# A change to a kernel

A Trainium2 kernel in raw Bass. Each change is traced through the code before it is run; then its result is given, and at the end why.

## The inputs

From the reference program:

~~~python
D_MODEL = 2048
BATCH = 1
SEQ = 128
DEPTH = 1
DEC_BATCH = 1
DEC_SEQ = 512
PAST_LEN = 128
GRID_W = 64
RET_HEADS = 8
RET_DK = 128
RET_DV = 128
D_RET = RET_HEADS * RET_DV
HG_HEADS = 8
HG_DK = 128
HG_DV = 128
D_HG = HG_HEADS * HG_DV
D_MIX = D_RET + D_HG
N_IN_PARTS = 9
D_IN = N_IN_PARTS * 1024
CHUNK = 64
ROPE_BASE = 10000.0
EPS = 1e-6
kernel_name = 'bidir_retention_hgrn2_hybrid_step'
F32 = jnp.float32
_drawn_inputs = setup_inputs
def setup_inputs(seed: int = 0) -> dict:
    key = jax.random.key(seed)
    ks = jax.random.split(key, 20)
    nrm = jax.random.normal
    state_ret_shape = (DEC_BATCH, DEPTH, RET_HEADS, RET_DK, RET_DV)
    state_hg_shape = (DEC_BATCH, DEPTH, HG_HEADS, HG_DK, HG_DV)
    base_decay = jnp.log(2.0 ** (-5.0 - jnp.arange(RET_HEADS, dtype=F32)))
    return {
        'x_prompt': nrm(ks[0], (BATCH, SEQ, D_MODEL), F32),
        'x_sample': nrm(ks[1], (DEC_BATCH, DEC_SEQ, D_MODEL), F32),
        'state_ret_fwd': nrm(ks[2], state_ret_shape, F32),
        'state_ret_bwd': nrm(ks[3], state_ret_shape, F32),
        'state_hgrn_fwd': nrm(ks[4], state_hg_shape, F32),
        'state_hgrn_bwd': nrm(ks[5], state_hg_shape, F32),
        'c': nrm(ks[6], (DEC_BATCH, D_MODEL), F32),
        'c_ctx': nrm(ks[7], (D_MODEL,), F32),
        'norm_w': 1.0 + 0.02 * nrm(ks[8], (DEPTH, D_MODEL), F32),
        'w_ada': 0.5 * D_MODEL ** -0.5 * nrm(ks[9], (DEPTH, D_MODEL, 3 * D_MODEL), F32),
        'b_ada': 0.02 * nrm(ks[10], (DEPTH, 3 * D_MODEL), F32),
        'w_in': D_MODEL ** -0.5 * nrm(ks[11], (DEPTH, D_MODEL, D_IN), F32),
        'ret_decay': base_decay[None, None, :] + 0.1 * nrm(ks[12], (DEPTH, 2, RET_HEADS), F32),
        'hg_lower_bounds': 0.1 * nrm(ks[13], (2, DEPTH + 1, D_HG), F32),
        'hg_norm_w': 1.0 + 0.02 * nrm(ks[14], (DEPTH, HG_DV), F32),
        'w_out': D_MIX ** -0.5 * nrm(ks[15], (DEPTH, D_MIX, D_MODEL), F32),
        'final_norm_w': 1.0 + 0.02 * nrm(ks[16], (D_MODEL,), F32),
    }
def setup_inputs(seed=0):
    import zlib
    import numpy as np
    out = dict(_drawn_inputs(seed))
    spreads = {}
    factors = {'state_hgrn_fwd': 5.947, 'state_hgrn_bwd': 6.983, 'hg_norm_w': 8.0, 'final_norm_w': 2.905}
    for name, (base, spread) in spreads.items():
        noise = np.random.default_rng([zlib.crc32(name.encode()), seed]).standard_normal(out[name].shape)
        drawn = base * np.exp(spread * noise) if base else spread * noise
        out[name] = __import__('jax').numpy.asarray(drawn.astype(out[name].dtype))
    for name, factor in factors.items():
        out[name] = (out[name] * factor).astype(out[name].dtype)
    return out
~~~

## The kernel

This version passes the check below. Parts that the changes do not touch are left out, as marked.

~~~python
from contextlib import ExitStack
import concourse.bass as bass
from concourse import mybir
P = 128
D_MODEL = 2048
KT = D_MODEL // P
CTX, LAT = 128, 512
T = CTX + LAT
TILES = T // P
HALF = T // 2
HEADS = 8
PARTS = 9
HEAD_COLS = HEADS * P
CHUNKS = 2 * PARTS
KC = KT // 2
CHUNK_COLS = KC * P
# ... lines 17 to 27 stand in the diff
EPS = 1e-6
# ... lines 29 to 32 left out
I32 = mybir.dt.int32
# ... lines 34 to 48 stand in the diff
    ctx = ExitStack()
    with ctx:
        def sb(name, shape, dt=F32):
            return ctx.enter_context(nc.sbuf_tensor(name, shape, dt))
        class Signal:
            def __init__(self, name, each=1):
                self.sem, self.each = ctx.enter_context(nc.semaphore(name)), each
            def at(self, h, k=None):
                return self.each * h + (self.each if k is None else k)
        def due(signal, h, k=None):
            value = signal.at(h, k)
            return not isinstance(value, int) or value > 0
        con = sb("con", [P, NCONST])
# ... lines 62 to 68 left out
        ps = ctx.enter_context(nc.psum_tensor("ps", [P, 8, 512], F32))
        mod_dram = nc.dram_tensor("mod_scratch", (GROUPS, 3 * D_MODEL), F32).ap()
        gate_dram = nc.dram_tensor("gate_scratch", (2, D_MODEL), F32).ap()
# ... lines 72 to 122 left out
        x_in = area[:, X0:X0 + TILES * D_MODEL].rearrange("p (t n) -> p t n", t=TILES)
# ... lines 124 to 133 left out
        STAGES = 9
        o_raw = area[:, RET0:RET0 + STAGES * T].rearrange("p (s n) -> p s n", s=STAGES)
        gates = area[:, RET0:RET0 + 2 * D_MODEL].rearrange("p (s n) -> p s n", s=2)
        fnw = area[:, RET0 + 2 * D_MODEL:RET0 + 3 * D_MODEL]
        assert RET0 + 3 * D_MODEL <= RET1 and RET0 + STAGES * T <= RET1
        x_res = area[:, HG0:HG0 + TILES * D_MODEL].rearrange("p (t n) -> p t n", t=TILES)
# ... lines 140 to 157 left out
        ssq4 = sc(TILES * OUT_BLOCKS).rearrange("p (t n) -> p t n", t=TILES)
        ssq_out, var_o, rstd_o, newt_o = sc(TILES), sc(TILES), sc(TILES), sc(TILES)
        dec = sc(2 * TILES).rearrange("p (s t) -> p s t", s=2)
# ... lines 161 to 167 stand in the diff
        cs_ready = Signal("cs_ready")
# ... lines 169 to 171 left out
        a_landed = [Signal(f"a_landed{j}", 16) for j in range(WCHUNKS)]
        a_hi, a_lo, a_used = Signal("a_hi", KT), Signal("a_lo", KT), Signal("a_used", KT)
# ... lines 174 to 180 stand in the diff
        wt_hi, wt_lo, wt_used = Signal("wt_hi", CHUNKS), Signal("wt_lo", CHUNKS), Signal("wt_used", CHUNKS)
# ... lines 182 to 188 left out
        r_sq, r_state, r_rms, r_out = Signal("r_sq"), Signal("r_state"), Signal("r_rms", 2), Signal("r_out", 2)
        pe_rswap, pe_rtok, pe_rs = Signal("pe_rswap"), Signal("pe_rtok"), Signal("pe_rs", 5)
        pe_ro, pe_rss = Signal("pe_ro"), Signal("pe_rss")
        r_S0, r_stored, r_state_stored = Signal("r_S0", 32), Signal("r_stored", 16), Signal("r_state_stored", 32)
# ... lines 193 to 206 left out
        o_landed = [Signal(f"o_landed{j}", 16) for j in range(STAGES)]
# ... lines 208 to 216 stand in the diff
        w_in_v = w_in[0].rearrange("(p k) n -> p k n", k=KT)
# ... lines 218 to 224 left out
        def tiles(ap):
            return ap.rearrange("p (t n) -> p t n", n=P)
# ... lines 227 to 239 stand in the diff
            def load_ada(nb, j, gate):
                if gate:
                    if due(a_lo, nb - 1, WK * (j + 1)):
                        sp.wait_ge(a_lo.sem, a_lo.at(nb - 1, WK * (j + 1)))
                sp.dma_start(ada_raw[:, j, :].rearrange("p (k n) -> p k n", k=WK),
                             w_ada_v[:, j * WK:(j + 1) * WK, bass.ds(nb * WIDE, WIDE)]).then_inc(a_landed[j].sem, 16)
            def ada_block(nb):
                for j in range(WCHUNKS):
                    load_ada(nb, j, not isinstance(nb, int) or nb > 0)
            sp.dma_start(c_raw[:, 0, :], c_ctx.rearrange("(p k) -> p k", k=KT)).then_inc(c_in.sem, 16)
            sp.dma_start(c_raw[:, 1, :], c[0].rearrange("(p k) -> p k", k=KT)).then_inc(c_in.sem, 16)
            ada_block(0)
            sp.dma_start(lgr, ret_decay.rearrange("l s h -> l (s h)").broadcast_to([P, 2 * HEADS])).then_inc(small_in.sem, 16)
            sp.dma_start(lb_in, hg_lower.rearrange("s l (h d) -> (s l h) d", d=P)).then_inc(small_in.sem, 16)
# ... lines 254 to 260 stand in the diff
                ada_block(nb)
            with sp.Fori(4, ADA_BLOCKS) as nb:
                ada_block(nb)
            def load(h, n):
# ... lines 265 to 273 left out
                i, half = n // 2, n % 2
# ... lines 275 to 277 left out
            def store_states(h, new_f, new_b, buf, ready, stored):
                sp.wait_ge(ready.sem, ready.at(h))
# ... lines 280 to 285 stand in the diff
                    sp.dma_start(mod_cols[:, :, 2, :], mod_dram[:, 2 * D_MODEL:3 * D_MODEL].rearrange("g (p k) -> p g k", k=KT)
                                 ).then_inc(gate_in.sem, 16)
                if n == 10 and prev is None:
                    sp.wait_ge(gate_steps.sem, gate_steps.at(1))
                    sp.dma_start(gate_dram.rearrange("w (p k) -> p w k", k=KT), gate_cols).then_inc(gate_stored.sem, 16)
# ... lines 291 to 318 left out
            last = HEADS - 1
            items(4, None, last)
            items(6, None, last)
            def load_o(kt):
                if kt >= STAGES:
                    if due(o_lo, kt - STAGES):
                        sp.wait_ge(o_lo.sem, o_lo.at(kt - STAGES))
                if kt < HEADS:
                    sp.wait_ge(r_stored.sem, r_stored.at(kt))
                else:
                    if due(h_stored, kt - HEADS):
# ... lines 330 to 336 stand in the diff
                    if due(d_lo, 0, m - 1):
                        sp.wait_ge(d_lo.sem, d_lo.at(0, m - 1))
                sp.dma_start(raw[:, m % 2, :].rearrange("p (k n) -> p k n", k=WK),
# ... lines 340 to 347 stand in the diff
            for m in range(3, 3 + (2 * HEADS - 1 - STAGES) // 2):
                load_o(STAGES + 2 * (m - 3))
                load_o(STAGES + 2 * (m - 3) + 1)
                load_w_out(m)
# ... lines 352 to 370 stand in the diff
            sp.wait_ge(r_state_stored.sem, r_state_stored.at(last))
            sp.wait_ge(h_state_stored.sem, h_state_stored.at(last))
        @block.scalar
        def _(act):
# ... lines 375 to 377 left out
            def ada_block(nb, extra=None):
                for j in range(WCHUNKS):
                    act.wait_ge(a_landed[j].sem, a_landed[j].at(nb))
                    for kk in range(WK):
                        if not (isinstance(nb, int) and nb == 0 and j < 2):
                            if due(a_used, nb, WK * (j - 2) + kk + 1):
                                act.wait_ge(a_used.sem, a_used.at(nb, WK * (j - 2) + kk + 1))
                        w = slice(kk * WIDE, (kk + 1) * WIDE)
                        act.activation(w_hi[:, j % 2, w], ada_raw[:, j, w], ACT.Copy).then_inc(a_hi.sem, 1)
                    if extra is not None:
                        extra(j)
# ... lines 389 to 391 left out
            def stores(nb):
                def extra(j):
                    if j == 4:
                        store_row(nb - 1, (nb - 1) % 2)
                return extra
# ... lines 397 to 406 left out
            for t in range(TILES):
# ... lines 408 to 410 left out
                act.activation(junk_in, x_in[:, t, :], ACT.Square, accum_out=ssq[:, t:t + 1]).then_inc(x_sq.sem, 1)
            def with_rstd(j):
                stores(1)(j)
                if j == 1:
                    act.wait_ge(rstd_steps.sem, rstd_steps.at(0, 1))
# ... lines 416 to 433 stand in the diff
            def with_modulation(nb):
                def extra(j):
                    stores(nb)(j)
                    if nb == ADA_INPUT and j == 7:
                        for b in range(2):
                            if due(a_store[b], ADA_INPUT // 2 - 1):
                                act.wait_ge(a_store[b].sem, a_store[b].at(ADA_INPUT // 2 - 1))
# ... lines 441 to 454 stand in the diff
                    def extra(j):
                        if j == 4:
                            store_row(nb - 1, 1 - b)
                    ada_block(nb, extra)
            for nb in range(ADA_INPUT, ADA_BLOCKS):
                ada_block(nb, with_modulation(nb))
            store_row(ADA_BLOCKS - 1, 1)
            def high_context(half):
                ks = slice(half * KC, (half + 1) * KC)
                act.wait_ge(a_used.sem, a_used.at(ADA_BLOCKS - 1))
                act.activation(hT_hi[:, ks, 0:P], x_in[:, 0, :].rearrange("p (n k) -> p k n", k=KT)[:, ks, :],
                               ACT.Copy).then_inc(ctx_hi.sem, 1)
# ... lines 467 to 479 left out
            def items(n, h, prev):
# ... lines 481 to 549 left out
                if n == 12 or n == 14:
# ... lines 551 to 554 left out
                    act.activation(halves(F[:, s, :]), proj(5 + s), ACT.Exp, scale=-1.0).then_inc(h_ez.sem, 1)
                if n == 16:
                    projected(h, 7)
                    if due(pe_htok, h - 1):
# ... lines 559 to 564 stand in the diff
                        act.wait_ge(h_silu.sem, h_silu.at(h - 1))
                    for s in range(2):
                        col = bass.ds(s * HEADS + h, 1)
                        i = act.activation(rqd[:, s, :], rel[:, REL - LAT:REL], ACT.Exp, bias=dbias[:, col],
                                           scale=(lg if s == 0 else nlg)[:, col])
# ... lines 570 to 606 left out
            last = HEADS - 1
            items(CHUNKS - 1, last, None)
            def split_o(kt):
# ... lines 610 to 617 left out
                act.activation(hT_hi[:, kt, :], src, ACT.Copy).then_inc(o_hi.sem, 1)
            def split_w(m):
                act.wait_ge(d_landed[m % 2].sem, d_landed[m % 2].at(m // 2))
                if m >= 2:
                    if due(d_used, 0, m - 1):
                        act.wait_ge(d_used.sem, d_used.at(0, m - 1))
# ... lines 624 to 631 stand in the diff
            split_o(2 * HEADS - 1)
            def square(m):
                nb, t = m // TILES, evac_order(m // TILES)[m % TILES]
                act.wait_ge(d_ev.sem, d_ev.at(0, m + 1))
                if m:
# ... lines 637 to 653 stand in the diff
            v.memset(eps_col, EPS)
            def newton(out, x, tmp, step):
                step(v.tensor_tensor(tmp, out, out, ALU.mult))
                step(v.tensor_tensor(tmp, tmp, x, ALU.mult))
                step(v.tensor_scalar(tmp, tmp, -0.5, 1.5, ALU.mult, ALU.add))
                step(v.tensor_tensor(out, out, tmp, ALU.mult))
# ... lines 660 to 674 left out
            def ada_block(nb, extra=None):
                for j in range(WCHUNKS):
                    for kk in range(WK):
                        dve.wait_ge(a_hi.sem, a_hi.at(nb, WK * j + kk + 1))
                        w = slice(kk * WIDE, (kk + 1) * WIDE)
                        v.tensor_tensor(w_lo[:, j % 2, w], ada_raw[:, j, w], w_hi[:, j % 2, w].bitcast(F32),
                                        ALU.subtract).then_inc(a_lo.sem, 1)
                    if extra is not None:
                        extra(j)
# ... lines 684 to 737 left out
            def rows(nb):
                def extra(j):
                    if j == 1:
                        mod_block((nb - 1) // 2, (nb - 1) % 2)
                return extra
            def mod_step(i, count=[0]):
                count[0] += 1
# ... lines 745 to 751 stand in the diff
            def low_context(half):
                ks = slice(half * KC, (half + 1) * KC)
                dve.wait_ge(ctx_hi.sem, ctx_hi.at(0, half + 1))
                v.tensor_tensor(hT_lo[:, ks, 0:P], x_in[:, 0, :].rearrange("p (n k) -> p k n", k=KT)[:, ks, :],
                                hT_hi[:, ks, 0:P].bitcast(F32), ALU.subtract).then_inc(ctx_lo.sem, 1)
            def with_modulation(nb):
                def extra(j):
                    rows(nb)(j)
                    if nb == ADA_INPUT + 1 and j == 1:
                        dve.wait_ge(mods_in.sem, mods_in.at(1))
                        mod_step(v.tensor_tensor(mods, mod_cols[:, 0:2, 0:2, :], mod_cols[:, 2:4, 0:2, :], ALU.add))
                        mod_step(v.tensor_tensor(mods, mods, bias_cols[:, 0:2, :].unsqueeze(1).broadcast_to([P, 2, 2, KT]), ALU.add))
                        for w in range(2):
# ... lines 765 to 777 stand in the diff
                    def extra(j):
                        if j == 1:
                            mod_block(pair - 1 + b, 1 - b)
# ... lines 781 to 791 left out
            def items(n, h, prev):
# ... lines 793 to 878 left out
                if n == 9:
                    reciprocal_half(rsg, 1, r_silu)
                    dve.wait_ge(r_silu.sem, r_silu.at(h, 3))
# ... lines 882 to 887 stand in the diff
# ... lines 888 to 891 left out
                    v.tensor_tensor(strip, strip, tmp, ALU.add).then_inc(strip_x.sem, 1)
# ... lines 893 to 961 left out
            last = HEADS - 1
            items(CHUNKS - 1, last, None)
            def split_o(kt):
                dve.wait_ge(o_hi.sem, o_hi.at(kt))
                src = hr if kt == 2 * HEADS - 1 else o_raw[:, kt % STAGES, :]
                v.tensor_tensor(hT_lo[:, kt, :], src, hT_hi[:, kt, :].bitcast(F32), ALU.subtract).then_inc(o_lo.sem, 1)
            def split_w(m):
                dve.wait_ge(d_hi.sem, d_hi.at(0, m + 1))
# ... lines 970 to 987 stand in the diff
                v.tensor_tensor(gated[:, m % 2, :], ps[:, out_bank(nb, t), :],
                                gates[:, 0 if t == 0 else 1, nb * WIDE:(nb + 1) * WIDE], ALU.mult).then_inc(d_gated.sem, 1)
            def add_part(m):
                nb, t = m // TILES, evac_order(m // TILES)[m % TILES]
# ... lines 992 to 1021 stand in the diff
            def items(n, h, prev):
                if prev is not None:
# ... lines 1024 to 1026 left out
                    if 1 <= n <= LEVELS:
                        level = n - 1
                        half = P >> (level + 1)
# ... lines 1030 to 1043 left out
                    if n == LEVELS + 1:
                        if due(pe_level, prev, LEVELS - 1):
                            pool.wait_ge(pe_level.sem, pe_level.at(prev, LEVELS - 1))
                        g.tensor_tensor(XE[:, 1, 1, :], K[:, 0, :], K[:, 1, :], ALU.add).then_inc(la.sem, 1)
# ... lines 1048 to 1053 stand in the diff
                if n == 15:
# ... lines 1055 to 1062 left out
            for k in range(KT):
                pool.wait_ge(h_hi.sem, h_hi.at(k))
                g.tensor_tensor(tiles(hT_lo[:, k, P:T]), x_in[:, 1:TILES, k::KT], tiles(hT_hi[:, k, P:T].bitcast(F32)),
                                ALU.subtract).then_inc(h_lo.sem, 1)
            head(0, None)
            head(1, 0)
            with pool.Fori(2, HEADS) as h:
# ... lines 1070 to 1075 stand in the diff
            pe.wait_ge(cs_ready.sem, cs_ready.at(0))
            def ada_block(nb, b, extra=None):
# ... lines 1078 to 1089 left out
            def transposes(nb):
                def extra(j):
                    k = (nb - 2) * WCHUNKS + j
                    bank = 4 + 2 * (k % 2)
# ... lines 1094 to 1107 stand in the diff
            for nb in range(2, 4):
                ada_block(nb, nb % 2, transposes(nb))
            with pe.Fori(2, ADA_BLOCKS // 2) as pair:
                for b in range(2):
                    ada_block(2 * pair + b, b)
            pe.wait_ge(h_lo.sem, h_lo.at(KT - 1))
            freed = {0: (h_graw, 1, None), 1: (h_v, 1, None), 2: (r_q, 0, None), 3: (r_k, 0, None), 4: (r_v, 0, None),
                     5: (r_silu, 0, 4), 6: (h_q, 0, None), 7: (h_ez, 0, 1), 8: (h_ez, 0, 2)}
            def chunk(h, n):
                i, half = n // 2, n % 2
                if isinstance(h, int) and h == 0 and n < 2:
                    pe.wait_ge(ctx_lo.sem, ctx_lo.at(0, n + 1))
                pe.wait_ge(wt_lo.sem, wt_lo.at(h, n + 1))
                if half == 0:
                    signal, back, k = freed[i]
                    if due(signal, h - back, k):
# ... lines 1124 to 1133 left out
            def stage(n, h, prev):
# ... lines 1135 to 1188 left out
                        mm(ctx_sums(h), ones, hsq[:, 0:P], start=True, stop=True).then_inc(pe_hss.sem, 1)
# ... lines 1190 to 1195 stand in the diff
                        pe.wait_ge(h_rms.sem, h_rms.at(h - 1, 1))
# ... lines 1197 to 1241 left out
            last = HEADS - 1
            def out_tile(nb, j, kk, t):
                m, k = nb * WCHUNKS + j, j * WK + kk
                w = slice(kk * WIDE, (kk + 1) * WIDE)
                out = ps[:, out_bank(nb, t), :]
# ... lines 1247 to 1287 stand in the diff
_STATE = (1, 1, HEADS, P, P)
_OUTS = [(1, CTX, D_MODEL), (1, LAT, D_MODEL), _STATE, _STATE, _STATE, _STATE]
def _constants():
    import numpy as np
    con = np.zeros((P, NCONST), np.float32)
# ... lines 1293 to 1321 left out
    con = _constants()
# ... lines 1323 to 1329 left out
~~~

## The check

Each version is built for the chip and then run in the instruction-level simulator with its race detector on. The run must end, and the outputs must be finite and agree with the reference within bounds. A version can fail by a data race, a semaphore race, a deadlock, NaN or inf, wrong values, a read of memory that it has not written, or a refusal by the build. The simulator fills memory that was never written with NaN and refuses most reads of bytes that still belong to an earlier tile.

## Change 1, to the kernel above

~~~diff
--- before.py
+++ after.py
@@ -17,11 +17,13 @@
 WIDE = 512
 WK = CHUNK_COLS // WIDE
 WCHUNKS = KT // WK
+EARLY = 3
 ADA_BLOCKS = 3 * D_MODEL // WIDE
 ADA_INPUT = 2 * D_MODEL // WIDE
 GROUPS = 4
 GROUP = P // GROUPS
 OUT_BLOCKS = D_MODEL // WIDE
+OUT_CHUNKS = (OUT_BLOCKS + 1) * WCHUNKS
 LEVELS = 7
 PRODUCTS = LEVELS + 1
 DK_SCALE = float(P) ** -0.5
@@ -34,15 +36,16 @@
 ALU = mybir.AluOpType
 ACT = mybir.ActivationFunctionType
 AX_X = mybir.AxisListType.X
-C_IDENT, C_SWAP, C_ONES = 0, P, 2 * P
-C_COS = 3 * P
+C_IDENT, C_POS = 0, P
+NSTART = P + 4
+C_SWAP, C_ONES = NSTART, NSTART + P
+C_COS = C_ONES + P
 C_SIN = C_COS + LAT
 C_REL = C_SIN + LAT
 REL = LAT + LAT - P
 C_MASK = C_REL + REL
 C_RESET = C_MASK + LEVELS * P
-C_POS = C_RESET + T
-NCONST = C_POS + 4
+NCONST = C_RESET + T
 def layer(nc, x_prompt, x_sample, s_ret_f, s_ret_b, s_hg_f, s_hg_b, c, c_ctx, norm_w, w_ada, b_ada,
           w_in, ret_decay, hg_lower, hg_norm_w, w_out, final_norm_w, consts,
           y_prompt, y_sample, n_ret_f, n_ret_b, n_hg_f, n_hg_b):
@@ -161,7 +164,7 @@
         eps_col = sc(1)
         lgu2 = sc(2 * HEADS)
         c_in, small_in = Signal("c_in", 16), Signal("small_in", 16)
-        x_landed = Signal("x_landed", 16)
+        con_start, x_landed = Signal("con_start", 16), Signal("x_landed", 16)
         c_steps, c_exp = Signal("c_steps"), Signal("c_exp")
         lg_steps, lg_act = Signal("lg_steps"), Signal("lg_act")
         lb_pe = Signal("lb_pe")
@@ -174,7 +177,7 @@
         a_row, a_store = Signal("a_row"), [Signal(f"a_store{j}", 16) for j in range(2)]
         mods_in, mod_steps = Signal("mods_in", 16), Signal("mod_steps")
         gate_in, gate_steps, gate_stored = Signal("gate_in", 16), Signal("gate_steps"), Signal("gate_stored", 16)
-        x_tr, x_evac = Signal("x_tr"), Signal("x_evac")
+        x_tr, x_evac = Signal("x_tr"), [Signal("x_evac_act"), Signal("x_evac_dve")]
         h_mod, h_hi, h_lo = Signal("h_mod"), Signal("h_hi"), Signal("h_lo")
         ctx_hi, ctx_lo = Signal("ctx_hi", 2), Signal("ctx_lo", 2)
         landed = [Signal(f"landed{j}", 16 * CHUNKS // 3) for j in range(3)]
@@ -208,9 +211,12 @@
         o_hi, o_lo = Signal("o_hi"), Signal("o_lo")
         d_landed = [Signal(f"d_landed{j}", 16) for j in range(2)]
         d_hi, d_lo, d_used = Signal("d_hi", WCHUNKS), Signal("d_lo", WCHUNKS), Signal("d_used", WCHUNKS)
-        gates_in, res_in = Signal("gates_in", 16), Signal("res_in", 16)
+        res_in = [Signal(f"res_in{nb}", 4 * 16) for nb in range(OUT_BLOCKS)]
+        fnw_in, weighted = Signal("fnw_in", 16), Signal("weighted", (OUT_BLOCKS - 1) * TILES)
         d_gated, d_ev, d_sq = Signal("d_gated", TILES), Signal("d_ev", TILES), Signal("d_sq", TILES)
-        fin_steps, fin_act, y_ready, y_stored = Signal("fin_steps"), Signal("fin_act"), Signal("y_ready"), Signal("y_stored", 16)
+        d_tile = Signal("d_tile")
+        fin_steps, fin_act = Signal("fin_steps", 6), Signal("fin_act", 2)
+        y_left, y_right, y_stored = [Signal("y_left_dve"), Signal("y_left_act")], Signal("y_right"), Signal("y_stored", 16)
         con_in = Signal("con_in", 16)
         A, BB, C, DD = 4, 5, 6, 7
         w_ada_v = w_ada[0].rearrange("(p k) n -> p k n", k=KT)
@@ -227,13 +233,18 @@
         def blocks(ap, level):
             return ap.rearrange("p (b n) -> p b n", n=P >> level)
         def evac_order(nb):
-            return [0, 1, 2, 3, 4] if nb % 2 == 0 else [3, 4, 0, 1, 2]
+            return [3, 4, 0, 1, 2] if nb == 1 else [0, 1, 2, 3, 4]
         def out_bank(nb, t):
             return ((0, 1, 2, 3, BB), (A, C, DD, 0, 1))[nb % 2][t]
         def ctx_scores(h, level):
             return ps[:, BB if h is not None or level == 0 else DD, 0:P]
         def ctx_sums(h):
             return ps[:, BB, 0:P] if h is not None else ps[:, DD, P:2 * P]
+        def split_at(n):
+            return {1: (0,), 2: (1,)}.get(n, (n - 2,) if 4 <= n < 2 + WCHUNKS else ())
+        def modulated_at(chunk):
+            first, last = (2 * (chunk - 1)) // 3, (2 * chunk) // 3
+            return range(max(first, 0), min(last, KT)) if chunk >= 2 else range(0)
         block = ctx.enter_context(nc.Block())
         @block.sync
         def _(sp):
@@ -254,7 +265,7 @@
             sp.dma_start(nw, norm_w[0].rearrange("(p k) -> p k", k=KT)).then_inc(small_in.sem, 16)
             sp.dma_start(hnw, hg_norm_w.rearrange("l p -> p l")).then_inc(small_in.sem, 16)
             sp.dma_start(bias_cols, b_ada[0].rearrange("(s p k) -> p s k", s=3, k=KT)).then_inc(small_in.sem, 16)
-            sp.dma_start(con[:, :], consts).then_inc(con_in.sem, 16)
+            sp.dma_start(con[:, 0:NSTART], consts[:, 0:NSTART]).then_inc(con_start.sem, 16)
             sp.dma_start(x_in[:, 0, :], x_prompt[0]).then_inc(x_landed.sem, 16)
             sp.dma_start(x_in[:, 1:TILES, :], x_sample[0].rearrange("(t p) n -> p t n", p=P)).then_inc(x_landed.sem, 16)
             for nb in range(1, 4):
@@ -280,6 +291,8 @@
                 for s, new in enumerate((new_f, new_b)):
                     sp.dma_start(new[0, 0, bass.ds(h, 1)].rearrange("h d v -> (h d) v"), buf[:, s, :]).then_inc(stored.sem, 16)
             def items(n, h, prev):
+                if n == 2 and prev is None:
+                    sp.dma_start(con[:, NSTART:NCONST], consts[:, NSTART:NCONST]).then_inc(con_in.sem, 16)
                 if n == 3 and prev is None:
                     for b in range(2):
                         sp.wait_ge(a_store[b].sem, a_store[b].at(ADA_BLOCKS // 2 - 1))
@@ -330,7 +343,7 @@
                         sp.wait_ge(h_stored.sem, h_stored.at(kt - HEADS))
                 sp.dma_start(o_raw[:, kt % STAGES, :], o_dram[kt]).then_inc(o_landed[kt % STAGES].sem, 16)
             def load_w_out(m):
-                nb, j = m // WCHUNKS, m % WCHUNKS
+                nb, j = min(m // WCHUNKS, OUT_BLOCKS - 1), m % WCHUNKS
                 if m < 2:
                     sp.wait_ge(wt_lo.sem, wt_lo.at(last))
                 else:
@@ -340,8 +353,11 @@
                              w_out_v[:, j * WK:(j + 1) * WK, nb * WIDE:(nb + 1) * WIDE]).then_inc(d_landed[m % 2].sem, 16)
             load_w_out(0)
             load_w_out(1)
-            sp.wait_ge(r_stored.sem, r_stored.at(last))
             for kt in range(STAGES):
+                if kt == 0:
+                    sp.wait_ge(r_out.sem, r_out.at(last))
+                if kt == STAGES - 1:
+                    sp.wait_ge(r_stored.sem, r_stored.at(last))
                 load_o(kt)
             load_w_out(2)
             items(8, None, last)
@@ -352,19 +368,24 @@
             for m in range(m + 1, WCHUNKS + 2):
                 load_w_out(m)
             sp.wait_ge(h_state_stored.sem, h_state_stored.at(last))
-            for m in range(WCHUNKS + 2, OUT_BLOCKS * WCHUNKS):
+            def load_residual(nb):
+                at = slice(nb * WIDE, (nb + 1) * WIDE)
+                sp.dma_start(x_res[:, 0, at], x_prompt[0, :, at]).then_inc(res_in[nb].sem, 16)
+                sp.dma_start(x_res[:, 1:TILES, at], x_sample[0, :, at].rearrange("(t p) n -> p t n", p=P)).then_inc(res_in[nb].sem, 16)
+                for w in range(2):
+                    sp.dma_start(gates[:, w, at], gate_dram[w:w + 1, at].broadcast_to([P, WIDE])).then_inc(res_in[nb].sem, 16)
+            sp.wait_ge(gate_stored.sem, gate_stored.at(0))
+            sp.wait_ge(o_lo.sem, o_lo.at(2 * HEADS - 1))
+            for m in range(WCHUNKS + 2, OUT_CHUNKS):
+                i = m - WCHUNKS - 2
+                if i % 2 == 0 and i // 2 < OUT_BLOCKS:
+                    load_residual(i // 2)
+                if i == 2 * OUT_BLOCKS:
+                    sp.dma_start(fnw, final_norm_w.rearrange("(l n) -> l n", l=1).broadcast_to([P, D_MODEL])).then_inc(fnw_in.sem, 16)
                 load_w_out(m)
-                if m == WCHUNKS + 2:
-                    sp.wait_ge(o_lo.sem, o_lo.at(2 * HEADS - 1))
-                    sp.dma_start(x_res[:, 0, :], x_prompt[0]).then_inc(res_in.sem, 16)
-                    sp.dma_start(x_res[:, 1:TILES, :], x_sample[0].rearrange("(t p) n -> p t n", p=P)).then_inc(res_in.sem, 16)
-                    sp.wait_ge(gate_stored.sem, gate_stored.at(0))
-                    for w in range(2):
-                        sp.dma_start(gates[:, w, :], gate_dram[w:w + 1, :].broadcast_to([P, D_MODEL])
-                                     ).then_inc(gates_in.sem, 16)
-                    sp.dma_start(fnw, final_norm_w.rearrange("(l n) -> l n", l=1).broadcast_to([P, D_MODEL])).then_inc(gates_in.sem, 16)
             for t in range(TILES):
-                sp.wait_ge(y_ready.sem, y_ready.at(t))
+                sp.wait_ge(y_right.sem, y_right.at(t))
+                sp.wait_ge(y_left[t % 2].sem, y_left[t % 2].at(t // 2))
                 out = y_prompt[0] if t == 0 else y_sample[0, (t - 1) * P:t * P, :]
                 sp.dma_start(out, x_res[:, t, :]).then_inc(y_stored.sem, 16)
             sp.wait_ge(y_stored.sem, y_stored.at(TILES - 1))
@@ -416,18 +437,6 @@
                     act.activation(rstd, var, ACT.Ln).then_inc(rstd_act.sem, 1)
                     act.wait_ge(rstd_act.sem, rstd_act.at(0))
                     act.activation(rstd, rstd, ACT.Exp, scale=-0.5).then_inc(rstd_act.sem, 1)
-            def with_transposes(nb):
-                def extra(j):
-                    stores(nb)(j)
-                    k = (nb - 2) * WCHUNKS + j - 1
-                    if k >= 0:
-                        evacuate_x(k)
-                return extra
-            def evacuate_x(k):
-                bank = 4 + 2 * (k % 2)
-                act.wait_ge(x_tr.sem, x_tr.at(k))
-                act.activation(x_in[:, 1:TILES, k::KT], tiles(ps[:, bank, :]), ACT.Copy)
-                act.activation(x_in[:, 0, k::KT], ps[:, bank + 1, 0:P], ACT.Copy).then_inc(x_evac.sem, 1)
             def high_input(k):
                 act.wait_ge(h_mod.sem, h_mod.at(k))
                 act.activation(tiles(hT_hi[:, k, P:T]), x_in[:, 1:TILES, k::KT], ACT.Copy).then_inc(h_hi.sem, 1)
@@ -441,14 +450,22 @@
                         for s in range(2):
                             act.dma_start(mod_cols[:, :, s, :], mod_dram[:, s * D_MODEL:(s + 1) * D_MODEL].rearrange(
                                 "g (p k) -> p g k", k=KT)).then_inc(mods_in.sem, 16)
-                    k = (nb - ADA_INPUT - 1) * WCHUNKS + j - 3
-                    if 0 <= k < KT:
+                    for k in modulated_at((nb - ADA_INPUT - 1) * WCHUNKS + j - 1):
                         high_input(k)
+                return extra
+            def with_transposes(nb):
+                def extra(j):
+                    stores(nb)(j)
+                    k = (nb - 2) * WCHUNKS + j - 1
+                    if k >= 0 and k % 2 == 0:
+                        bank = 4 + 2 * (k % 2)
+                        act.wait_ge(x_tr.sem, x_tr.at(k))
+                        act.activation(x_in[:, 1:TILES, k::KT], tiles(ps[:, bank, :]), ACT.Copy)
+                        act.activation(x_in[:, 0, k::KT], ps[:, bank + 1, 0:P], ACT.Copy).then_inc(x_evac[0].sem, 1)
                 return extra
             ada_block(1, with_rstd)
             for nb in range(2, 4):
                 ada_block(nb, with_transposes(nb))
-            evacuate_x(KT - 1)
             with act.Fori(2, ADA_INPUT // 2) as pair:
                 for b in range(2):
                     nb = 2 * pair + b
@@ -559,6 +576,8 @@
                         act.wait_ge(pe_htok.sem, pe_htok.at(h - 1))
                     act.activation(halves(hvT), proj(7), ACT.Copy).then_inc(h_v.sem, 1)
                 if n == 13:
+                    if prev is None:
+                        act.wait_ge(con_in.sem, con_in.at(0))
                     act.wait_ge(strip_x.sem, strip_x.at(h, 3))
                     act.activation(strip, strip, ACT.Exp).then_inc(strip_e.sem, 1)
                     if due(h_silu, h - 1):
@@ -624,8 +643,7 @@
                 act.activation(w_hi[:, m % 2, :], raw[:, m % 2, :], ACT.Copy).then_inc(d_hi.sem, 1)
             for n in range(13):
                 items(n, None, last)
-                j = n - 2
-                if 0 <= j < WCHUNKS:
+                for j in split_at(n):
                     for kt in range(WK * j, min(WK * j + WK, 2 * HEADS - 1)):
                         split_o(kt)
                     split_w(j)
@@ -637,17 +655,31 @@
                     act.wait_ge(d_sq.sem, d_sq.at(0, m))
                 act.activation(junk_out, x_res[:, t, nb * WIDE:(nb + 1) * WIDE], ACT.Square,
                                accum_out=ssq4[:, t, nb:nb + 1]).then_inc(d_sq.sem, 1)
-            for m in range(WCHUNKS, OUT_BLOCKS * WCHUNKS):
+            def last_norm(group, tokens):
+                act.wait_ge(fin_steps.sem, fin_steps.at(group, 2))
+                act.activation(rstd_o[:, tokens], var_o[:, tokens], ACT.Ln).then_inc(fin_act.sem, 1)
+                act.wait_ge(fin_act.sem, fin_act.at(group, 1))
+                act.activation(rstd_o[:, tokens], rstd_o[:, tokens], ACT.Exp, scale=-0.5).then_inc(fin_act.sem, 1)
+            def finish_left(t):
+                act.wait_ge(fin_steps.sem, fin_steps.at(0 if t < EARLY else 1))
+                act.wait_ge(weighted.sem, weighted.at(0))
+                x = x_res[:, t, 0:D_MODEL - WIDE]
+                act.activation(x, x, ACT.Copy, scale=rstd_o[:, t:t + 1]).then_inc(y_left[1].sem, 1)
+            for m in range(WCHUNKS, OUT_CHUNKS):
                 nb, j = m // WCHUNKS, m % WCHUNKS
                 split_w(m)
-                if nb and 2 <= j < 2 + TILES:
-                    square((nb - 1) * TILES + j - 2)
-            for t in range(TILES):
+                if nb < OUT_BLOCKS and 3 <= j < 3 + TILES:
+                    square((nb - 1) * TILES + j - 3)
+                if nb == OUT_BLOCKS and 2 <= j < 2 + EARLY:
+                    square((OUT_BLOCKS - 1) * TILES + j - 2)
+                if nb == OUT_BLOCKS and j == 5:
+                    last_norm(0, slice(0, EARLY))
+                if nb == OUT_BLOCKS and j == 7:
+                    finish_left(1)
+            for t in range(EARLY, TILES):
                 square((OUT_BLOCKS - 1) * TILES + t)
-            act.wait_ge(fin_steps.sem, fin_steps.at(0, 2))
-            act.activation(rstd_o, var_o, ACT.Ln).then_inc(fin_act.sem, 1)
-            act.wait_ge(fin_act.sem, fin_act.at(0))
-            act.activation(rstd_o, rstd_o, ACT.Exp, scale=-0.5).then_inc(fin_act.sem, 1)
+            last_norm(1, slice(EARLY, TILES))
+            finish_left(3)
         @block.vector
         def _(dve):
             v = nc.vector
@@ -745,7 +777,7 @@
                 i.then_inc(mod_steps.sem, 1)
                 dve.wait_ge(mod_steps.sem, mod_steps.at(0, count[0]))
             def modulate(k):
-                dve.wait_ge(x_evac.sem, x_evac.at(k))
+                dve.wait_ge(x_evac[k % 2].sem, x_evac[k % 2].at(k // 2))
                 for w, x in ((0, x_in[:, 0, k::KT]), (1, x_in[:, 1:TILES, k::KT])):
                     i = v.tensor_scalar(x, x, mods[:, w, 1, k:k + 1], mods[:, w, 0, k:k + 1], ALU.mult, ALU.add)
                 i.then_inc(h_mod.sem, 1)
@@ -765,13 +797,25 @@
                             i = v.scalar_tensor_tensor(out=mods[:, w, 1, :], in0=mods[:, w, 1, :], scalar=1.0, in1=nw,
                                                        op0=ALU.add, op1=ALU.mult)
                         mod_step(i)
-                    k = (nb - ADA_INPUT - 1) * WCHUNKS + j - 2
-                    if 0 <= k < KT:
+                    for k in modulated_at((nb - ADA_INPUT - 1) * WCHUNKS + j):
                         modulate(k)
+                return extra
+            def odd_input(k):
+                bank = 4 + 2 * (k % 2)
+                dve.wait_ge(x_tr.sem, x_tr.at(k))
+                v.tensor_copy(x_in[:, 1:TILES, k::KT], tiles(ps[:, bank, :]))
+                v.tensor_copy(x_in[:, 0, k::KT], ps[:, bank + 1, 0:P]).then_inc(x_evac[1].sem, 1)
+            def with_transposes(nb):
+                def extra(j):
+                    rows(nb)(j)
+                    k = (nb - 2) * WCHUNKS + j - 1
+                    if k % 2 == 1 and k > 0:
+                        odd_input(k)
                 return extra
             ada_block(1, block_1)
             for nb in range(2, 4):
-                ada_block(nb, rows(nb))
+                ada_block(nb, with_transposes(nb))
+            odd_input(KT - 1)
             with dve.Fori(2, ADA_INPUT // 2) as pair:
                 for b in range(2):
                     nb = 2 * pair + b
@@ -882,6 +926,8 @@
                     v.tensor_tensor(halves(rsg), halves(rsg), proj(3), ALU.mult).then_inc(r_silu.sem, 1)
                 if n == 12:
                     tmp = sT[:, 0:REL]
+                    if prev is None:
+                        dve.wait_ge(con_in.sem, con_in.at(0))
                     if due(r_sT, h - 1):
                         dve.wait_ge(r_sT.sem, r_sT.at(h - 1))
                     if due(pe_rss, h - 1):
@@ -970,18 +1016,24 @@
                 v.tensor_tensor(w_lo[:, m % 2, :], raw[:, m % 2, :], w_hi[:, m % 2, :].bitcast(F32), ALU.subtract).then_inc(d_lo.sem, 1)
             for n in range(13):
                 items(n, None, last)
-                j = n - 2
-                if 0 <= j < WCHUNKS:
+                for j in split_at(n):
                     for kt in range(WK * j, min(WK * j + WK, 2 * HEADS - 1)):
                         split_o(kt)
                     split_w(j)
             split_o(2 * HEADS - 1)
             def gate_part(m):
                 nb, t = m // TILES, evac_order(m // TILES)[m % TILES]
-                dve.wait_ge(d_used.sem, d_used.at(nb))
-                if m == 0:
-                    dve.wait_ge(gates_in.sem, gates_in.at(2))
-                    dve.wait_ge(res_in.sem, res_in.at(1))
+                if nb < OUT_BLOCKS - 1:
+                    dve.wait_ge(d_used.sem, d_used.at(nb))
+                elif t < EARLY:
+                    dve.wait_ge(d_used.sem, d_used.at(nb))
+                elif t < TILES - 1:
+                    if due(d_tile, t - EARLY):
+                        dve.wait_ge(d_tile.sem, d_tile.at(t - EARLY))
+                else:
+                    dve.wait_ge(d_used.sem, d_used.at(nb + 1))
+                if m % TILES == 0:
+                    dve.wait_ge(res_in[nb].sem, res_in[nb].at(0))
                 if m >= 2:
                     if due(d_ev, 0, m - 1):
                         dve.wait_ge(d_ev.sem, d_ev.at(0, m - 1))
@@ -992,30 +1044,58 @@
                 dve.wait_ge(d_gated.sem, d_gated.at(0, m + 1))
                 x = x_res[:, t, nb * WIDE:(nb + 1) * WIDE]
                 v.tensor_tensor(x, x, gated[:, m % 2, :], ALU.add).then_inc(d_ev.sem, 1)
-            def finish_block(nb):
-                for m in range(nb * TILES, (nb + 1) * TILES):
+            def finish(nb, first, last):
+                for m in range(nb * TILES + first, nb * TILES + last):
                     gate_part(m)
-                    if m > nb * TILES:
+                    if m > nb * TILES + first:
                         add_part(m - 1)
-                add_part((nb + 1) * TILES - 1)
-            for m in range(WCHUNKS, OUT_BLOCKS * WCHUNKS):
-                nb, j = m // WCHUNKS, m % WCHUNKS
-                split_w(m)
-                if nb and j == 1:
-                    finish_block(nb - 1)
-            finish_block(OUT_BLOCKS - 1)
+                add_part(nb * TILES + last - 1)
             def fin_step(i, count=[0]):
                 count[0] += 1
                 i.then_inc(fin_steps.sem, 1)
                 dve.wait_ge(fin_steps.sem, fin_steps.at(0, count[0]))
-            dve.wait_ge(d_sq.sem, d_sq.at(OUT_BLOCKS - 1))
-            fin_step(v.reduce_sum(ssq_out, ssq4, AX_X))
-            fin_step(v.tensor_scalar(var_o, ssq_out, 1.0 / D_MODEL, EPS, ALU.mult, ALU.add))
-            dve.wait_ge(fin_act.sem, fin_act.at(1))
-            newton(rstd_o, var_o, newt_o, fin_step)
-            for t in range(TILES):
-                v.scalar_tensor_tensor(out=x_res[:, t, :], in0=x_res[:, t, :], scalar=rstd_o[:, t:t + 1], in1=fnw,
-                                       op0=ALU.mult, op1=ALU.mult).then_inc(y_ready.sem, 1)
+            def variance(tokens, squares):
+                dve.wait_ge(d_sq.sem, d_sq.at(OUT_BLOCKS - 1, squares))
+                fin_step(v.reduce_sum(ssq_out[:, tokens], ssq4[:, tokens, :], AX_X))
+                fin_step(v.tensor_scalar(var_o[:, tokens], ssq_out[:, tokens], 1.0 / D_MODEL, EPS, ALU.mult, ALU.add))
+            def last_norm(group, tokens):
+                dve.wait_ge(fin_act.sem, fin_act.at(group))
+                newton(rstd_o[:, tokens], var_o[:, tokens], newt_o[:, tokens], fin_step)
+            def finish_left(t):
+                dve.wait_ge(weighted.sem, weighted.at(0))
+                x = x_res[:, t, 0:D_MODEL - WIDE]
+                v.tensor_scalar(x, x, rstd_o[:, t:t + 1], None, ALU.mult).then_inc(y_left[0].sem, 1)
+            def finish_right(t):
+                x, weight = x_res[:, t, D_MODEL - WIDE:], fnw[:, D_MODEL - WIDE:]
+                v.scalar_tensor_tensor(out=x, in0=x, scalar=rstd_o[:, t:t + 1], in1=weight,
+                                       op0=ALU.mult, op1=ALU.mult).then_inc(y_right.sem, 1)
+            for m in range(WCHUNKS, OUT_CHUNKS):
+                nb, j = m // WCHUNKS, m % WCHUNKS
+                split_w(m)
+                if nb < OUT_BLOCKS:
+                    if j == 1:
+                        finish(nb - 1, 0, 2)
+                    if j == 2:
+                        finish(nb - 1, 2, TILES)
+                else:
+                    if 1 <= j < 1 + EARLY:
+                        finish(OUT_BLOCKS - 1, j - 1, j)
+                    if j == 5:
+                        variance(slice(0, EARLY), EARLY)
+                    if j == 6:
+                        last_norm(0, slice(0, EARLY))
+                        finish_right(0)
+                        finish_left(0)
+                    if j == 7:
+                        finish_right(1)
+                        finish_right(2)
+                        finish_left(2)
+            finish(OUT_BLOCKS - 1, EARLY, TILES)
+            variance(slice(EARLY, TILES), TILES)
+            last_norm(1, slice(EARLY, TILES))
+            finish_right(3)
+            finish_right(4)
+            finish_left(4)
         @block.gpsimd
         def _(pool):
             g = nc.gpsimd
@@ -1048,6 +1128,8 @@
                 if h is None:
                     return
                 if n == 13:
+                    if prev is None:
+                        pool.wait_ge(con_in.sem, con_in.at(0))
                     pool.wait_ge(pe_rswap.sem, pe_rswap.at(h))
                     g.tensor_tensor(rq[:, P:T], rq[:, P:T], cos, ALU.mult)
                     g.tensor_tensor(rk[:, P:T], rk[:, P:T], cos, ALU.mult).then_inc(rope_cos.sem, 1)
@@ -1070,6 +1152,12 @@
                 head(h, h - 1)
             for n in range(LEVELS + 2):
                 items(n, None, HEADS - 1)
+            pool.wait_ge(fnw_in.sem, fnw_in.at(0))
+            for m in range((OUT_BLOCKS - 1) * TILES):
+                nb, t = m // TILES, evac_order(m // TILES)[m % TILES]
+                at = slice(nb * WIDE, (nb + 1) * WIDE)
+                pool.wait_ge(d_sq.sem, d_sq.at(0, m + 1))
+                g.tensor_tensor(x_res[:, t, at], x_res[:, t, at], fnw[:, at], ALU.mult).then_inc(weighted.sem, 1)
         @block.tensor
         def _(pe):
             mm = nc.tensor.matmul
@@ -1094,14 +1182,14 @@
                     if k == 0:
                         pe.wait_ge(x_scaled.sem, x_scaled.at(TILES - 1))
                     if k >= 2:
-                        if due(x_evac, k - 2):
-                            pe.wait_ge(x_evac.sem, x_evac.at(k - 2))
+                        if due(x_evac[k % 2], k // 2 - 1):
+                            pe.wait_ge(x_evac[k % 2].sem, x_evac[k % 2].at(k // 2 - 1))
                     for t in range(1, TILES):
                         nc.tensor.transpose(ps[:, bank, tile_cols(t - 1)], x_in[:, t, k::KT], ident)
                     nc.tensor.transpose(ps[:, bank + 1, 0:P], x_in[:, 0, k::KT], ident).then_inc(x_tr.sem, 1)
                 return extra
             ada_block(0, 0)
-            pe.wait_ge(con_in.sem, con_in.at(0))
+            pe.wait_ge(con_start.sem, con_start.at(0))
             pe.wait_ge(small_in.sem, small_in.at(4))
             nc.tensor.transpose(ps[:, A, 0:4 * HEADS], lb_in, con[0:4 * HEADS, C_IDENT:C_IDENT + 4 * HEADS]).then_inc(lb_pe.sem, 1)
             ada_block(1, 1)
@@ -1190,6 +1278,8 @@
                 if h is None:
                     return
                 if n == 12:
+                    if prev is None:
+                        pe.wait_ge(con_in.sem, con_in.at(0))
                     pe.wait_ge(r_q.sem, r_q.at(h))
                     pe.wait_ge(r_k.sem, r_k.at(h))
                     if due(h_rms, h - 1, 1):
@@ -1247,41 +1337,71 @@
                 mm(out, hT_hi[:, k, tile_cols(t)], w_hi[:, m % 2, w], start=k == 0, stop=False)
                 mm(out, hT_hi[:, k, tile_cols(t)], w_lo[:, m % 2, w], start=False, stop=False)
                 return mm(out, hT_lo[:, k, tile_cols(t)], w_hi[:, m % 2, w], start=False, stop=k == KT - 1)
-            def first_block(j, kk):
+            def first_block(j, kk, tokens=range(TILES)):
                 pe.wait_ge(d_lo.sem, d_lo.at(0, j + 1))
                 pe.wait_ge(o_lo.sem, o_lo.at(WK * j + kk))
                 if j == 0 and kk == 0:
                     pe.wait_ge(h_graw.sem, h_graw.at(last))
                     pe.wait_ge(h_v.sem, h_v.at(last))
-                for t in range(TILES):
+                for t in tokens:
                     i = out_tile(0, j, kk, t)
-                if kk == WK - 1:
+                if kk == WK - 1 and TILES - 1 in tokens:
                     i.then_inc(d_used.sem, 1)
             for n in range(12):
                 stage(n, None, last)
-                if 3 <= n < 10:
+                if 2 <= n < 10:
                     for kk in range(WK):
-                        first_block(n - 3, kk)
+                        if n == 2:
+                            first_block(0, kk, range(TILES - 1))
+                        elif n == 3:
+                            first_block(0, kk, range(TILES - 1, TILES))
+                        else:
+                            first_block(n - 3, kk)
                 if n == 10:
                     first_block(WCHUNKS - 1, 0)
             first_block(WCHUNKS - 1, 1)
-            for nb in range(1, OUT_BLOCKS):
-                for j in range(WCHUNKS):
-                    m = nb * WCHUNKS + j
-                    pe.wait_ge(d_lo.sem, d_lo.at(0, m + 1))
+            def bank_read(nb, t):
+                if nb == 1 and t == 3 or nb == 3 and t == 3:
+                    if due(d_ev, nb - 1, 1):
+                        pe.wait_ge(d_ev.sem, d_ev.at(nb - 1, 1))
+                if nb == 1 and t == 4 or nb == 3 and t == 4:
+                    if due(d_ev, nb - 1, 2):
+                        pe.wait_ge(d_ev.sem, d_ev.at(nb - 1, 2))
+                if nb == 2 and t < 2:
+                    if due(d_ev, nb - 1, t + 1):
+                        pe.wait_ge(d_ev.sem, d_ev.at(nb - 1, t + 1))
+                if nb == 3 and t == 0:
+                    if due(d_ev, nb - 2):
+                        pe.wait_ge(d_ev.sem, d_ev.at(nb - 2))
+            for nb in range(1, OUT_BLOCKS - 1):
+                late = (3, 4) if nb % 2 else (0, 1)
+                early = [t for t in range(TILES) if t not in late]
+                for chunks, tokens in (((0, 1), early), ((0, 1), late)):
+                    for j in chunks:
+                        pe.wait_ge(d_lo.sem, d_lo.at(nb, j + 1))
+                        for t in tokens:
+                            if j == 0:
+                                bank_read(nb, t)
+                            for kk in range(WK):
+                                i = out_tile(nb, j, kk, t)
+                        if tokens is late:
+                            i.then_inc(d_used.sem, 1)
+                for j in range(2, WCHUNKS):
+                    pe.wait_ge(d_lo.sem, d_lo.at(nb, j + 1))
                     for t in range(TILES):
-                        if j == 0 and nb % 2 == 0 and t < 2:
-                            if due(d_ev, nb - 1, t + 1):
-                                pe.wait_ge(d_ev.sem, d_ev.at(nb - 1, t + 1))
-                        if j == 0 and nb % 2 == 1:
-                            if t == 0:
-                                if due(d_ev, nb - 2):
-                                    pe.wait_ge(d_ev.sem, d_ev.at(nb - 2))
-                            if t >= 3:
-                                if due(d_ev, nb - 1, t - 2):
-                                    pe.wait_ge(d_ev.sem, d_ev.at(nb - 1, t - 2))
                         for kk in range(WK):
                             i = out_tile(nb, j, kk, t)
+                    i.then_inc(d_used.sem, 1)
+            for half, tokens in enumerate((range(EARLY), range(EARLY, TILES))):
+                for j in range(WCHUNKS):
+                    pe.wait_ge(d_lo.sem, d_lo.at(OUT_BLOCKS - 1 + half, j + 1))
+                    for t in tokens:
+                        if j == 0:
+                            bank_read(OUT_BLOCKS - 1, t)
+                        for kk in range(WK):
+                            i = out_tile(OUT_BLOCKS - 1, j, kk, t)
+                        if half and j == WCHUNKS - 1 and t < TILES - 1:
+                            i.then_inc(d_tile.sem, 1)
                     i.then_inc(d_used.sem, 1)
 _INS = ["x_prompt", "x_sample", "state_ret_fwd", "state_ret_bwd", "state_hgrn_fwd", "state_hgrn_bwd", "c", "c_ctx",
         "norm_w", "w_ada", "b_ada", "w_in", "ret_decay", "hg_lower_bounds", "hg_norm_w", "w_out", "final_norm_w"]
~~~

### Trace

1. The hunks in order.
 - Constants: EARLY = 3, OUT_CHUNKS = 40. `con` is reordered so that ident and pos (columns 0 to NSTART) come first.
 - Signals: `con_start` is new, `x_evac` becomes two signals, `res_in` is one per block, `fnw_in`, `weighted`, `d_tile`, `y_left`, `y_right` are new, and `fin_steps` counts 6 and `fin_act` 2 per group.
 - Helpers: `evac_order`, `split_at`, `modulated_at`.
 - Sync: constants in two DMAs, `load_w_out` for 40 chunks, residual and gates by column block, y stores on two signals.
 - Scalar: even x evacuations only, `high_input` scheduled by `modulated_at`, a two-group final norm.
 - Vector: odd x evacuations, `modulate` scheduled by `modulated_at`, split finish.
 - Pool: `con_in` wait, `fnw` multiply.
 - Tensor: `con_start`, per-parity evacuation waits, a new order of output tiles.

2. Constants. NSTART = 132, so the first DMA brings ident and pos. PE now waits `con_start.at(0)` = 16 before the lb transpose. The remainder is sent at `n == 2 and prev is None`, and the consumers of swap, rel and cos get `con_in` waits at n = 12 and 13. The early readers of pos are in omitted lines, so their ordering cannot be settled here.

3. x evacuation. PE uses bank 4 + 2*(k % 2): even k writes 4 and 5, odd k writes 6 and 7. Scalar takes even k while `k >= 0 and k % 2 == 0`: nb=2 j=1 gives k=0, nb=3 j=7 gives k=14. Does k=-1 slip through on Vector, since -1 % 2 is 1? The term `k > 0` stops it. Vector takes 1, 3, ..., 13 and then `odd_input(KT - 1)` takes 15. PE at k=2 waits `x_evac[0].at(0)` = 1, at k=3 `x_evac[1].at(0)` = 1, at k=15 `x_evac[1].at(6)` = 7. Each is the previous user of the same banks. Only the second copy of a pair increments; Scalar and Vector queues are strict FIFO per the Trainium skill's PSUM page, and the increment rides the last copy. `modulate(k)` waits `x_evac[k % 2].at(k // 2)`, for k=15 the value 8. Eight odd evacuations exist. The counts agree.

4. Schedule of `modulate`. WK = 1024 / 512 = 2, so WCHUNKS = 8. ADA_INPUT = 4096 / 512 = 8 and ADA_BLOCKS = 12. Vector calls `for k in modulated_at((nb - ADA_INPUT - 1) * WCHUNKS + j)`. For nb=8 the argument is -8 to -1, and `if chunk >= 2 else range(0)` gives nothing. For nb=9 it is 0 to 7, for nb=10 8 to 15, for nb=11 16 to 23. Do those reach all 16 values of k?
 - chunk 2: range(2//3, 4//3) = range(0, 1), k=0.
 - chunk 3: range(1, 2), k=1.
 - chunk 4: range(2, 2), none.
 - chunk 12: range(22//3, 8) = range(7, 8), k=7.
 - chunk 23: range(44//3, 46//3) = range(14, 15), k=14.
 k=15 needs 2*chunk//3 = 16, so chunk 24. The largest argument is 23. Vector modulates k = 0 to 14, and `h_mod` ends at 15 from this schedule.

5. Schedule of `high_input`. Scalar's argument has `j - 1`, so its largest is 2*8 + 7 - 1 = 22. chunk 21 gives range(13, 14), k=13; chunk 22 gives range(42//3, 44//3) = range(14, 14), none. Scalar issues k = 0 to 13, so `h_hi` reaches 14 in its twelve blocks.
 Could an unchanged omitted line supply the tail? The removed schedule was `j - 3` on Scalar, reaching 20, and `j - 2` on Vector, reaching 21, each cut by `k < KT`. It already covered all 16, so a tail call in an unchanged line would have handled a k twice. On Scalar the printed lines after the loop are `store_row(ADA_BLOCKS - 1, 1)` and `high_context`, and no added line there calls `high_input`.

6. Consumers. Pool runs `for k in range(KT): pool.wait_ge(h_hi.sem, h_hi.at(k))`. k=13 asks 14 and passes; k=14 asks 15 and stays. Pool has then given `h_lo` 14 increments. PE, after its ada blocks, has `pe.wait_ge(h_lo.sem, h_lo.at(KT - 1))`, value 16. PE therefore never begins the projection chunks, which the Scalar and Vector `items` depend on. All of this holds on every schedule.

7. The final part, briefly. fin_steps per group is 2 in `variance` plus 4 in `newton` = 6; Scalar waits 2 and then 8, and `fin_act` waits 1, 2, 3, 4 fit. `y_left[t % 2].at(t // 2)`: Vector does 0, 2, 4 and Scalar does 1, 3, matching 1, 2, 3 and 1, 2. `weighted` is 15, and Pool makes 15 multiplies, each after `d_sq` m + 1. `d_used`: blocks 0, 1 and 2 give 24, the two halves of the last block give 16, total 40, which matches the 40 chunks. `d_tile` increments for t = 3 only within `t < TILES - 1`, and Vector waits `d_tile.at(0)` = 1 for t=3. None of this is reached.

8. Possible earlier failures. The x evacuations are ordered by step 3. The new DMA of the second half of `con` writes its own columns. The residual loads lie after the stall. The only unresolved item before it is the omitted readers of pos, and nothing printed shows a fault there.

9. Weighing. The evacuation split and the final counts close. The rate of two k per three chunks falls short: 15 values on Vector and 14 on Scalar against 16 awaited. Pool should stop at `h_hi` 15 and PE at `h_lo` 16, with every later stage behind them. This is certain and independent of timing, so the expected first failure is a hang.

Verdict before the run: it deadlocks (chance of passing: 3 in 100).

### Result

The version deadlocked.

~~~text
DeadlockException: Deadlock detected!
simulate(): machine quiescent with 20 timeline(s) still parked — deadlock:
  core 0 I-1250: parked on SemWait { wait: SyncWait { sync_type: semaphore, id: 146, ant_name: Some("wt_used"), wait_mode: sem_ge_imm, wait_value: Some(1), wait_reg: None }, receive_overhead_ns: 8 }
  core 0 I-208: parked on SemWait { wait: SyncWait { sync_type: semaphore, id: 145, ant_name: Some("wt_lo"), wait_mode: sem_ge_imm, wait_value: Some(3), wait_reg: None }, receive_overhead_ns: 0 }
  core 0 I-2660: parked on SemWait { wait: SyncWait { sync_type: semaphore, id: 144, ant_name: Some("wt_hi"), wait_mode: sem_ge_imm, wait_value: Some(3), wait_reg: None }, receive_overhead_ns: 7 }
[cut]
~~~

## Trying a fix

Steps 4 to 6 found it: `wt_used` 1, `wt_hi` 3 and `wt_lo` 3 fit PE held at `h_lo` 16; the list is cut. `modulated_at` must finish by Scalar's argument 22. Separately, `finish_right` reads `fnw` with no `fnw_in` wait before it; the patch adds one on Vector.

~~~diff
--- before.py
+++ after.py
@@ -244,5 +244,5 @@
             return {1: (0,), 2: (1,)}.get(n, (n - 2,) if 4 <= n < 2 + WCHUNKS else ())
         def modulated_at(chunk):
-            first, last = (2 * (chunk - 1)) // 3, (2 * chunk) // 3
+            first, last = (3 * (chunk - 1)) // 4, (3 * chunk) // 4
             return range(max(first, 0), min(last, KT)) if chunk >= 2 else range(0)
         block = ctx.enter_context(nc.Block())
@@ -1085,4 +1085,5 @@
                     if j == 6:
                         last_norm(0, slice(0, EARLY))
+                        dve.wait_ge(fnw_in.sem, fnw_in.at(0))
                         finish_right(0)
                         finish_left(0)
~~~

Chunk 2 gives k = 0 and chunk 22 gives range(15, 16), with consecutive ranges meeting, so Vector and Scalar each handle all 16 values once, none earlier than in the old schedule. `h_hi` and `h_lo` then reach 16. The added `fnw_in` wait has its DMA issued at m = 18 and cannot close a cycle. The main risk is a reader of the late constants in left-out lines, or a fault in the reordered output blocks. Chance of passing: 83 in 100.

The patched version passed the check.

The pass bears out the missing work in `modulated_at`; the patched version was not run on a chip. It cures the hang: chunk 22 gives k=15. It gives up the rate of two k per three chunks; calls for the missing k after the block loops would keep it. The `fnw_in` hunk was not tested alone. The added wait stands before `finish_right(0)`; `finish_right(1)` and later calls follow the `weighted` wait in `finish_left(0)`, and Pool gives `weighted` only after its own `fnw_in` wait.

## Why change 1 failed

The deciding rule is the code's own: a `wait_ge` needs that many increments. The Trainium skill's page on debugging hangs names unsatisfiable semaphore waits as a cause, so a chip would hang too (not run). Before the change each chunk took one k, so the offsets `j - 2` and `j - 3` still left room for all 16 inside the twelve blocks.

The trace in hindsight. Steps 4 to 6 decided it and hold. Step 5 dismissed an unseen tail call soundly, since the removed schedules already covered all 16 values. Step 2 left the early readers of pos open because their lines are left out; the patched version keeps the split constant load, so its pass settles that in the simulator. Step 7's counts (40 `d_used`, 15 `weighted`) were not reached by the failing run, but the patched version contains those lines and ran to the end. That step did not ask what orders the first `finish_right` after the load of `fnw`.

To carry over. When a change slows the rate at which items are issued inside a fixed loop, evaluate the schedule at the largest argument each engine reaches, offset included, and compare the count with what the consumers await.
